# Causal gated convolution block, squared-ReLU MLP and final RMS norm, fp32

A Trainium2 kernel in Tile, and a series of changes to it. Each change is traced through the code, then its result is given.

The kernel runs one layer on 512 tokens: an RMS norm, a gated input projection, a 31-tap depthwise convolution, a layer norm with SiLU, an output projection, a second RMS norm, a squared-ReLU MLP and a final RMS norm. `Stream` loads weight chunks ahead of use and splits each into a high and a low F32R part, and `mm3` adds three matmuls per product into PSUM. Vector, Scalar and GpSimd share the splits, taps and sums, and the second MLP matrix, apart from its last 512 rows, is applied through seven block products per column half of each group. Tiles come from pools whose tags each share a fixed number of slots; a tile takes a slot at its first write and frees it after its last access. Dependencies between tiles order the engines, and several stretches keep code order under `tc.manual_schedule()`.

## The inputs

The reference program's inputs, by name, type and shape:

~~~text
x: float32 [1, 512, 2048]
norm1_g: float32 [1, 2048]
norm2_g: float32 [1, 2048]
mlp_w1: float32 [1, 2048, 8192]
mlp_w2: float32 [1, 8192, 2048]
cc_w_in: float32 [1, 2048, 4096]
cc_b_in: float32 [1, 4096]
cc_dw: float32 [1, 31, 2048]
cc_dw_b: float32 [1, 2048]
cc_ln_g: float32 [1, 2048]
cc_ln_b: float32 [1, 2048]
cc_w_out: float32 [1, 2048, 2048]
cc_b_out: float32 [1, 2048]
rw_mu: float32 [0, 6, 2048]
rw_w_rkv: float32 [0, 3, 2048, 2048]
rw_w0: float32 [0, 2048]
rw_w1: float32 [0, 2048, 96]
rw_w2: float32 [0, 96, 2048]
rw_a0: float32 [0, 2048]
rw_a1: float32 [0, 2048, 96]
rw_a2: float32 [0, 96, 2048]
rw_g1: float32 [0, 2048, 256]
rw_g2: float32 [0, 256, 2048]
rw_k_k: float32 [0, 2048]
rw_k_a: float32 [0, 2048]
rw_r_k: float32 [0, 32, 64]
rw_gn_g: float32 [0, 2048]
rw_gn_b: float32 [0, 2048]
rw_w_o: float32 [0, 2048, 2048]
sc_w_in: float32 [0, 2048, 6144]
sc_conv_w: float32 [0, 3, 2048]
sc_w_out: float32 [0, 2048, 2048]
fx_w_qkvf: float32 [0, 2048, 6160]
fx_b_f: float32 [0, 16]
fx_w_o: float32 [0, 2048, 2048]
final_g: float32 [2048]
~~~

## The kernel

This version passes the check below.

~~~python
from contextlib import ExitStack
import numpy as np
import concourse.bacc as bacc
import concourse.bass as bass
import concourse.tile as tile
from concourse import mybir
from concourse._compat import with_exitstack
from concourse.bass_utils import run_bass_kernel_spmd
from concourse.masks import make_identity
F32 = mybir.dt.float32
F32R = mybir.dt.float32r
AF = mybir.ActivationFunctionType
ALU = mybir.AluOpType
PSUM = bass.MemoryType.PSUM
P = 128
T = 512
D = 2048
FF = 8192
NT = D // P
NTOK = T // P
KC = 31
LN_EPS = 1e-5
RMS_EPS = 1e-6
GROUP = 8
NG = FF // P // GROUP
POOL_TAPS = 6
LAST_POOL = 8
PE_TAPS = (12, 10)
ACT_TAPS = (7, 3)
GATE_A = 15
GATE_B = 5
B_STEPS = (3, 2)
B_ACT = (1, 1)
B_PE = (4, 5)
B_SUMS = (2, 11, 13, 14)
B_DONE = 11
B_FROM = (6, 2)
C_EMIT = (3, 4, 8, 9)
AHEAD_OUT = (7, 9, 10, 11)
FIRST_POOL = 7
ADD_X = "ggvgvgggggvgggvg"
SQ_X = "avaavaavaavaavaa"
LO_W0 = "vvvvgvgg"
LO_A = "ggggvvgggvvvgvgg"
LO_B = "gvgvgvgvgvgvgvgv"
LO_C = "vvvg"
BLOCKS = ("11", "12", "21", "22")
LOADS = {"P1": ("11",), "P2": ("21",), "P3": (), "P4": (), "P5": ("12",), "P6": ("22",), "P7": ()}
ORDER = [("P1", 0), ("P5", 0), ("P2", 0), ("P1", 1), ("P5", 1), ("P2", 1), ("P6", 0), ("P6", 1), ("P3", 0), ("P3", 1),
         ("P7", 0), ("P7", 1), ("P4", 0), ("P4", 1)]
LEFT = {"P1": 0, "P7": 1, "P4": 2, "P2": 3, "P5": 4, "P6": 5, "P3": 6}
LATE = ("P1", "P5", "P2")
BANK = {"P1": "X", "P6": "X", "P7": "X", "P4": "X", "P5": "Y", "P3": "Y", "P2": "Z"}
READS = {"P1": "11", "P6": "12", "P7": "22", "P4": "21", "P5": "22", "P3": "12", "P2": "11"}
OPENS = ("P1", "P5", "P2")
V_G1, V_G2, V_BV, V_BG, V_DWB, V_LNG, V_LNB, V_BOUT = (16 * i for i in range(8))
V_DW = 128
V_END = V_DW + KC * NT
HT = T // 2
@with_exitstack
def trunk(ctx: ExitStack, tc: tile.TileContext, xT, vec, fg, w_in, w_out, w1, w2s, w2b, out):
    nc = tc.nc
    const = ctx.enter_context(tc.tile_pool(name="const", bufs=1))
    tmp = ctx.enter_context(tc.tile_pool(name="tmp", bufs=10))
    eps_rms = const.tile([P, 1], F32, name="eps_rms")
    root0 = const.tile([P, 1], F32, name="root0")
    shift = const.tile([P, T], F32, name="shift")
    big = ctx.enter_context(tc.tile_pool(name="big", bufs=16))
    wts = ctx.enter_context(tc.tile_pool(name="wts", bufs=4))
    front = ExitStack()
    early = front.enter_context(tc.tile_pool(name="early", bufs=1))
    psm = ctx.enter_context(tc.tile_pool(name="psm", bufs=6, space=PSUM))
    psx = ctx.enter_context(tc.tile_pool(name="psx", bufs=2, space=PSUM))
    def bank(tag="mm"):
        return (psm if tag == "mm" else psx).tile([P, 512], F32, tag=tag, name=tag)
    def engine(letter):
        return nc.vector if letter == "v" else nc.gpsimd
    class Plain:
        def __init__(self, src, eng):
            self.src, self.eng = src, eng
        def load(self):
            pass
        def make(self, hi, lo, cut=None):
            raw = wts.tile([P, 1024], F32, tag="raw", name="raw", bufs=4)
            for sl in (slice(0, cut), slice(cut, 1024)) if cut else (slice(0, 1024),):
                nc.sync.dma_start(out=raw[:, sl], in_=self.src[:, sl])
                nc.scalar.copy(out=hi[:, sl], in_=raw[:, sl])
                (nc.vector if sl.stop == cut else self.eng).tensor_tensor(out=lo[:, sl], in0=raw[:, sl], in1=hi[:, sl].bitcast(F32), op=ALU.subtract)
    class Sums:
        def __init__(self, src):
            self.src = src
            self.raw = {}
        def get(self, b, hs):
            if (b, hs) not in self.raw:
                pool, tag, n = (wts, "raw", 4) if b[1] == "2" else (mlp[0], "rb", 5)
                t = pool.tile([P, 1024], F32, tag=tag, name=f"b{b}", bufs=n)
                nc.sync.dma_start(out=t, in_=self.src[BLOCKS.index(b), hs])
                self.raw[b, hs] = t
            return self.raw[b, hs]
    class Factor:
        def __init__(self, sums, product, hs):
            self.sums, self.product, self.hs = sums, product, hs
        def load(self):
            for b in LOADS[self.product]:
                self.sums.get(b, self.hs)
        def make(self, hi, lo):
            b11, b12, b21, b22 = (self.sums.raw.get((b, self.hs)) for b in BLOCKS)
            sub = ALU.subtract
            if self.product == "P1":
                s = b11
            elif self.product == "P2":
                s = b21
            elif self.product == "P3":
                s = b22
            elif self.product == "P5":
                s = b11
                nc.gpsimd.tensor_tensor(out=s, in0=b12, in1=b11, op=sub)
            elif self.product == "P6":
                s = b11
                nc.gpsimd.tensor_tensor(out=s, in0=b22, in1=b11, op=sub)
            elif self.product == "P7":
                s = b12
                nc.gpsimd.tensor_tensor(out=s, in0=b22, in1=b12, op=sub)
            else:
                s = b11
                nc.gpsimd.tensor_tensor(out=s, in0=b21, in1=b11, op=sub)
            nc.scalar.copy(out=hi, in_=s)
            for sl in (slice(0, 512), slice(512, 1024)):
                st = bank("ax")
                nc.scalar.copy(out=st, in_=hi[:, sl].bitcast(F32))
                nc.vector.tensor_tensor(out=lo[:, sl], in0=s[:, sl], in1=st, op=sub)
    class Stream:
        AHEAD = 4
        LOAD = 2
        def __init__(self, items):
            self.items = items
            self.made = []
        def emit(self, cut=None):
            i = len(self.made)
            for x in self.items[i : i + self.LOAD + 1]:
                x.load()
            hi = wts.tile([P, 1024], F32R, tag="wh", name="wh")
            lo = wts.tile([P, 1024], F32R, tag="wl", name="wl")
            self.items[i].make(hi, lo, **({"cut": cut} if cut else {}))
            self.made.append((hi, lo))
        def get(self, i):
            while len(self.made) < min(i + 1 + self.AHEAD, len(self.items)):
                self.emit()
            return self.made[i]
    items = []
    for j in range(NT):
        items += [Plain(w_in[j, c], engine(LO_W0[4 * j + c]) if j < 2 else nc.gpsimd) for c in range(4)]
    for q in range(4):
        items += [Plain(w_out[q, c], nc.gpsimd) for c in range(0 if q else 4, 8)]
    for g in range(NG):
        items += [Plain(w1[g * GROUP + f, c], nc.gpsimd if c else nc.vector) for f in range(GROUP) for c in range(2)]
        if g < NG - 1:
            for q in range(2):
                sums = Sums(w2s[g, q])
                items += [Factor(sums, *x) for x in ORDER]
        else:
            for q in range(2):
                sums = Sums(w2s[g, q])
                items += [Factor(sums, x, 0) for x, hs in ORDER if hs == 0]
    stream = Stream(items)
    cursor = [0]
    mlp = [None]
    def chunk():
        got = stream.get(cursor[0])
        cursor[0] += 1
        return got
    v = early.tile([P, V_END], F32, name="v")
    nc.scalar.dma_start(out=v[:, :V_DW], in_=vec[:, :V_DW])
    def col(base, j):
        return v[:, base + j : base + j + 1]
    ident = early.tile([P, P], F32, name="ident")
    ones = early.tile([P, 1], F32, name="ones")
    nc.vector.memset(ones, 1.0)
    mean1 = early.tile([P, P], F32, name="mean1")
    nc.vector.memset(mean1, 1.0 / P)
    nc.vector.memset(eps_rms, RMS_EPS)
    nc.scalar.activation(out=root0, in_=eps_rms, func=AF.Sqrt)
    NU = 3
    us = [early.tile([P, KC - 1 + T], F32, name=f"u{i}") for i in range(NU)]
    for u in us:
        nc.vector.memset(u[:, : KC - 1], 0.0)
    def inv_sqrt(var, eps_tile, eps, n):
        s = tmp.tile([P, n], F32, tag="st", name="s")
        nc.scalar.activation(out=s, in_=var, func=AF.Sqrt, bias=eps_tile, scale=1.0)
        y = tmp.tile([P, n], F32, tag="st", name="y")
        nc.vector.reciprocal(out=y, in_=s)
        ve = tmp.tile([P, n], F32, tag="st", name="ve")
        nc.vector.tensor_scalar(out=ve, in0=var, scalar1=eps, scalar2=-0.5, op0=ALU.add, op1=ALU.mult)
        yy = tmp.tile([P, n], F32, tag="st", name="yy")
        nc.vector.tensor_tensor(out=yy, in0=y, in1=y, op=ALU.mult)
        nc.vector.tensor_tensor(out=yy, in0=yy, in1=ve, op=ALU.mult)
        r = tmp.tile([P, n], F32, tag="st", name="r")
        nc.vector.scalar_tensor_tensor(out=r, in0=yy, scalar=1.5, in1=y, op0=ALU.add, op1=ALU.mult)
        return r
    def col_sums(dst, acc):
        for b in range(NTOK):
            nc.tensor.matmul(out=dst[:, b : b + 1], lhsT=acc[:, b * P : (b + 1) * P], rhs=ones, start=True, stop=True)
    def spread(cols):
        ps = bank("ax")
        for b in range(NTOK):
            nc.tensor.matmul(out=ps[:, b * P : (b + 1) * P], lhsT=cols[:, b : b + 1].broadcast_to([P, P]), rhs=ident, start=True, stop=True)
        return ps
    def split_scaled(src, g, name):
        hi = big.tile([P, T], F32R, tag="hh", name=f"{name}h")
        lo = big.tile([P, T], F32R, tag="hl", name=f"{name}l")
        nc.scalar.activation(out=hi, in_=src, func=AF.Copy, scale=g)
        nc.vector.scalar_tensor_tensor(out=lo, in0=src, scalar=g, in1=hi.bitcast(F32), op0=ALU.mult, op1=ALU.subtract)
        return hi, lo
    def mm3(ps, w, x, first, last, **how):
        (wh, wl), (xh, xl) = w, x
        nc.tensor.matmul(out=ps, lhsT=wh, rhs=xh, start=first, stop=False, **how)
        nc.tensor.matmul(out=ps, lhsT=wh, rhs=xl, start=False, stop=False, **how)
        nc.tensor.matmul(out=ps, lhsT=wl, rhs=xh, start=False, stop=last, **how)
    acc1 = early.tile([P, T], F32, name="acc1")
    acc2 = early.tile([P, T], F32, name="acc2")
    xt = [early.tile([P, T], F32, tag="xa", bufs=16, name=f"xt{k}") for k in range(NT)]
    h = [None] * NT
    pvg = [None] * NT
    def in_chunk(j, c):
        if c == 0:
            pvg[j] = (bank(), bank())
        w = chunk()
        for i in range(4):
            in_tile(j, 4 * c + i, w)
    def in_tile(j, k, w):
        wh, wl = w
        for o, ps in zip((0, P), pvg[j]):
            sl = slice(k % 4 * 2 * P + o, k % 4 * 2 * P + o + P)
            mm3(ps, (wh[:, sl], wl[:, sl]), h[k], k == 0, k == NT - 1)
    gated = {}
    def gate(j):
        pv, pg = pvg[j]
        tg = early.tile([P, T], F32, tag="t", name="tg", bufs=4)
        nc.vector.tensor_tensor(out=tg, in0=row1, in1=pg, op=ALU.mult)
        tv = early.tile([P, T], F32, tag="t", name="tv", bufs=4)
        nc.vector.tensor_tensor(out=tv, in0=row1, in1=pv, op=ALU.mult)
        sig = early.tile([P, T], F32, tag="t", name="sig", bufs=4)
        nc.scalar.activation(out=sig, in_=tg, func=AF.Sigmoid, bias=col(V_BG, j))
        gated[j] = (tv, sig)
    def glu(j):
        pv, sig = gated[j]
        nc.vector.scalar_tensor_tensor(out=us[j % NU][:, KC - 1 :], in0=pv, scalar=col(V_BV, j), in1=sig, op0=ALU.add, op1=ALU.mult)
    def conv(j, pool_taps):
        u = us[j % NU]
        dj = big.tile([P, T], F32, tag="da", name=f"d{j}")
        def tap(k):
            return u[:, k : k + T], v[:, V_DW + j * KC + k : V_DW + j * KC + k + 1]
        pacc = None
        for k in range(pool_taps):
            a, w = tap(k)
            prod = early.tile([P, T], F32, tag="prod", name="prod", bufs=3)
            nc.scalar.activation(out=prod, in_=a, func=AF.Copy, scale=w)
            if k == 0:
                if j == 0:
                    first = prod
                    continue
                first = shift
            if pacc is None:
                pacc = early.tile([P, T], F32, tag="pacc", name="pacc", bufs=2)
                nc.gpsimd.tensor_tensor(out=pacc, in0=prod, in1=first, op=ALU.subtract if k == 0 else ALU.add)
            else:
                nc.gpsimd.tensor_tensor(out=pacc, in0=pacc, in1=prod, op=ALU.add)
        ca = [bank("ax"), bank("ax")]
        for n, k in enumerate(range(pool_taps, KC)):
            c = ca[n % 2]
            o = c if k < KC - 1 else dj
            a, w = tap(k)
            if n == 0:
                nc.vector.tensor_scalar(out=o, in0=a, scalar1=w, scalar2=col(V_DWB, j), op0=ALU.mult, op1=ALU.add)
            elif n == 1:
                nc.vector.tensor_scalar(out=o, in0=a, scalar1=w, scalar2=None, op0=ALU.mult)
            else:
                nc.vector.scalar_tensor_tensor(out=o, in0=a, scalar=w, in1=c, op0=ALU.mult, op1=ALU.add)
            if k == KC - 4:
                nc.vector.tensor_tensor(out=c, in0=c, in1=pacc, op=ALU.add)
            yield
        d.append(dj)
        nc.vector.tensor_tensor(out=dj, in0=dj, in1=ca[1 - n % 2], op=ALU.add)
    def sums(j):
        dj = d[j]
        if j == 0:
            ps = bank("ax")
            nc.tensor.matmul(out=ps, lhsT=mean1, rhs=dj, start=True, stop=True)
            nc.scalar.copy(out=shift, in_=ps)
            nc.vector.tensor_tensor(out=dj, in0=dj, in1=shift, op=ALU.subtract)
            nc.gpsimd.tensor_copy(out=acc1, in_=dj)
            nc.scalar.activation(out=acc2, in_=dj, func=AF.Square)
        else:
            nc.gpsimd.tensor_tensor(out=acc1, in0=acc1, in1=dj, op=ALU.add)
            sq = early.tile([P, T], F32, tag="t", name="sq", bufs=4)
            nc.scalar.activation(out=sq, in_=dj, func=AF.Square)
            nc.gpsimd.tensor_tensor(out=acc2, in0=acc2, in1=sq, op=ALU.add)
    def run(gen):
        for _ in gen:
            pass
    d = []
    make_identity(nc, ident)
    sums_on = [(nc.gpsimd, acc1) if c == "g" else (nc.vector, acc2) for c in ADD_X]
    with tc.manual_schedule():
        begun = set()
        pending = None
        def add(item):
            eng, acc, sq = item
            if sq is not acc:
                eng.tensor_tensor(out=acc, in0=acc, in1=sq, op=ALU.add)
        stream.AHEAD = 0
        for k in range(NT):
            nc.sync.dma_start(out=xt[k], in_=xT[:, k, :])
            if k % 4 == 1 and k > 1:
                stream.emit()
            h[k] = split_scaled(xt[k], col(V_G1, k), "x")
            if k == 0:
                stream.emit(cut=256)
            if pending:
                add(pending)
            eng, acc = sums_on[k]
            first = id(acc) not in begun
            begun.add(id(acc))
            sq = acc if first else early.tile([P, T], F32, tag="t", name="sq", bufs=4)
            if SQ_X[k] == "a":
                nc.scalar.activation(out=sq, in_=xt[k], func=AF.Square)
            else:
                nc.vector.tensor_tensor(out=sq, in0=xt[k], in1=xt[k], op=ALU.mult)
            pending = (eng, acc, sq)
        add(pending)
        if len(begun) > 1:
            nc.vector.tensor_tensor(out=acc1, in0=acc1, in1=acc2, op=ALU.add)
        nc.sync.dma_start(out=v[:, V_DW:], in_=vec[:, V_DW:])
        w0 = [chunk() for _ in range(4)]
        pvg[0] = (bank(), bank())
        for k in range(NT):
            in_tile(0, k, w0[k // 4])
            if k % 4 == 3:
                stream.emit()
        w1 = [chunk() for _ in range(4)]
        pvg[1] = (bank(), bank())
        st = bank("ax")
        col_sums(st, acc1)
        ms = tmp.tile([P, NTOK], F32, tag="st", name="ms")
        nc.vector.tensor_scalar(out=ms, in0=st[:, :NTOK], scalar1=1.0 / D, scalar2=None, op0=ALU.mult)
        r = inv_sqrt(ms, eps_rms, RMS_EPS, NTOK)
        in_tile(1, 0, w1[0])
        row1 = early.tile([P, T], F32, tag="row", name="row1", bufs=2)
        nc.scalar.copy(out=row1, in_=spread(r))
        for k in range(1, NT):
            in_tile(1, k, w1[k // 4])
        stream.AHEAD = 4
    for _ in range(4):
        stream.emit()
    gate(0)
    glu(0)
    run(conv(0, FIRST_POOL))
    wo = {}
    def out_ahead(c):
        raw = wts.tile([P, 1024], F32, tag="raw", name="raw", bufs=4)
        nc.sync.dma_start(out=raw, in_=w_out[0, c])
        for i in range(2):
            r = raw[:, i * 512 : (i + 1) * 512]
            hi = early.tile([P, 512], F32R, tag="xa", bufs=16, name="oh")
            lo = early.tile([P, 512], F32R, tag="xa", bufs=16, name="ol")
            nc.scalar.copy(out=hi, in_=r)
            engine(LO_C[c]).tensor_tensor(out=lo, in0=r, in1=hi.bitcast(F32), op=ALU.subtract)
            wo[2 * c + i] = (hi, lo)
    j = NT - 1
    diags = early.tile([P, max(*PE_TAPS, 1), P], F32, tag="dg", name="dg", bufs=1)
    for n in range(max(PE_TAPS)):
        k = KC - 1 - n
        nc.scalar.activation(out=diags[:, n, :], in_=ident, func=AF.Copy, scale=v[:, V_DW + j * KC + k : V_DW + j * KC + k + 1])
    for j in range(1, NT - 1):
        for c in range(4 if j > 1 else 0):
            in_chunk(j, c)
        if j in AHEAD_OUT:
            out_ahead(AHEAD_OUT.index(j))
        gate(j)
        sums(j - 1)
        glu(j)
        if j < NT - 2:
            run(conv(j, POOL_TAPS))
    j = NT - 1
    H = T // 2
    u = us[j % NU]
    dl = big.tile([P, T], F32, tag="da", name="dl")
    held = None
    class Half:
        def __init__(self, s):
            self.s = s
            self.sl = slice(s * H, (s + 1) * H)
            self.nv, self.np = ACT_TAPS[s], PE_TAPS[s]
        def tap(self, k):
            o = self.s * H + k
            return u[:, o : o + H], v[:, V_DW + j * KC + k : V_DW + j * KC + k + 1]
        def project(self, c):
            if c == 0:
                self.pv, self.pg = bank(), bank()
            wh, wl = held[c]
            for i in range(4):
                k = 4 * c + i
                x = (h[k][0][:, self.sl], h[k][1][:, self.sl])
                for o, ps in ((0, self.pv), (P, self.pg)):
                    sl = slice(i * 2 * P + o, i * 2 * P + o + P)
                    mm3(ps[:, :H], (wh[:, sl], wl[:, sl]), x, k == 0, k == NT - 1)
        def gate(self):
            tg = early.tile([P, H], F32, tag="t", name="tg", bufs=4)
            nc.vector.tensor_tensor(out=tg, in0=row1[:, self.sl], in1=self.pg[:, :H], op=ALU.mult)
            sig = early.tile([P, H], F32, tag="t", name="sig", bufs=4)
            nc.scalar.activation(out=sig, in_=tg, func=AF.Sigmoid, bias=col(V_BG, j))
            tv = early.tile([P, H], F32, tag="t", name="tv", bufs=4)
            nc.vector.tensor_tensor(out=tv, in0=row1[:, self.sl], in1=self.pv[:, :H], op=ALU.mult)
            nc.vector.scalar_tensor_tensor(out=u[:, KC - 1 + self.s * H : KC - 1 + (self.s + 1) * H], in0=tv,
                                           scalar=col(V_BV, j), in1=sig, op0=ALU.add, op1=ALU.mult)
        def act_taps(self, lo, hi):
            for k in range(lo, hi):
                a, w = self.tap(k)
                prod = early.tile([P, H], F32, tag="prod", name="prod", bufs=3)
                nc.scalar.activation(out=prod, in_=a, func=AF.Copy, scale=w)
                if k == 0:
                    self.pacc = early.tile([P, H], F32, tag="pah", name="pah", bufs=2)
                    nc.gpsimd.tensor_tensor(out=self.pacc, in0=prod, in1=shift[:, self.sl], op=ALU.subtract)
                else:
                    nc.gpsimd.tensor_tensor(out=self.pacc, in0=self.pacc, in1=prod, op=ALU.add)
        def pe_taps(self, lo, hi):
            if lo == 0:
                self.pe = bank()
            for n in range(lo, hi):
                nc.tensor.matmul(out=self.pe[:, :H], lhsT=diags[:, n, :], rhs=self.tap(KC - 1 - n)[0], start=n == 0, stop=n == self.np - 1)
        def dve_taps(self):
            dj = dl[:, self.sl]
            ca = [bank("ax")[:, :H], dj]
            end = KC - self.np
            for n, k in enumerate(range(self.nv, end)):
                c = ca[n % 2]
                a, w = self.tap(k)
                o = c
                if n == 0:
                    nc.vector.tensor_scalar(out=o, in0=a, scalar1=w, scalar2=col(V_DWB, j), op0=ALU.mult, op1=ALU.add)
                elif n == 1 and self.s:
                    nc.vector.tensor_scalar(out=o, in0=a, scalar1=w, scalar2=None, op0=ALU.mult)
                else:
                    nc.vector.scalar_tensor_tensor(out=o, in0=a, scalar=w, in1=self.pacc if n == 1 else c, op0=ALU.mult, op1=ALU.add)
                yield
            nc.vector.tensor_tensor(out=dj, in0=dj, in1=ca[0], op=ALU.add)
            yield
            if self.s:
                nc.vector.tensor_tensor(out=dj, in0=dj, in1=self.pacc, op=ALU.add)
                yield
            if self.np:
                nc.vector.tensor_tensor(out=dj, in0=dj, in1=self.pe[:, :H], op=ALU.add)
        def cols(self, base, src, first, last):
            for b in range(2):
                o = b * P + (self.s * H if src.shape[-1] == T else 0)
                nc.tensor.matmul(out=self.st[:, base + b : base + b + 1], lhsT=src[:, o : o + P], rhs=ones,
                                 start=first and b == 0, stop=last and b == 1)
        def base_sums(self):
            self.st = bank()
            self.cols(0, acc1, True, False)
            self.cols(2, acc2, False, False)
        def square(self):
            self.sq = early.tile([P, H], F32, tag="t", name="sq", bufs=4)
            nc.scalar.activation(out=self.sq, in_=dl[:, self.sl], func=AF.Square)
        def small(self, name):
            return tmp.tile([P, 2], F32, tag="st", name=name)
        def moments(self):
            m2 = tmp.tile([P, 4], F32, tag="st", name="m2")
            nc.vector.tensor_scalar(out=m2, in0=self.st[:, :4], scalar1=1.0 / D, scalar2=None, op0=ALU.mult)
            self.m, e2 = m2[:, :2], m2[:, 2:]
            var = self.small("var")
            nc.vector.tensor_tensor(out=var, in0=self.m, in1=self.m, op=ALU.mult)
            nc.vector.tensor_tensor(out=var, in0=e2, in1=var, op=ALU.subtract)
            self.var = self.small("var")
            nc.vector.tensor_scalar(out=self.var, in0=var, scalar1=0.0, scalar2=LN_EPS, op0=ALU.max, op1=ALU.add)
            self.root = self.small("root")
            nc.scalar.activation(out=self.root, in_=self.var, func=AF.Sqrt)
        def rstd(self):
            y = self.small("y")
            nc.vector.reciprocal(out=y, in_=self.root)
            yy = self.small("yy")
            nc.vector.tensor_tensor(out=yy, in0=y, in1=y, op=ALU.mult)
            nc.vector.scalar_tensor_tensor(out=yy, in0=yy, scalar=-0.5, in1=self.var, op0=ALU.mult, op1=ALU.mult)
            r = self.small("r")
            nc.vector.scalar_tensor_tensor(out=r, in0=yy, scalar=1.5, in1=y, op0=ALU.add, op1=ALU.mult)
            return r
        def put(self, i, cols):
            if i == 0:
                self.rows = bank("ax")
            for b in range(2):
                o = i * H + b * P
                nc.tensor.matmul(out=self.rows[:, o : o + P], lhsT=cols[:, b : b + 1].broadcast_to([P, P]), rhs=ident, start=True, stop=True)
            if i == 0:
                self.mean = early.tile([P, H], F32, tag="row", name="mean", bufs=2)
                nc.scalar.copy(out=self.mean, in_=self.rows[:, :H])
    vs = []
    class Norm:
        def __init__(self, k, halves, lo_eng):
            if len(vs) == k:
                vs.append((big.tile([P, T], F32R, tag="hh", name="vh"), big.tile([P, T], F32R, tag="hl", name="vl")))
            self.k, self.halves, self.lo_eng = k, halves, lo_eng
            sl = slice(halves[0].sl.start, halves[-1].sl.stop)
            self.hi, self.lo = (x[:, sl] for x in vs[k])
            self.d = d[k][:, sl]
        def centre(self):
            for x in self.halves:
                dx = d[self.k][:, x.sl]
                nc.vector.tensor_tensor(out=dx, in0=dx, in1=x.mean, op=ALU.subtract)
        def scale(self):
            for x in self.halves:
                dx = d[self.k][:, x.sl]
                nc.vector.tensor_tensor(out=dx, in0=dx, in1=x.rows[:, H:], op=ALU.mult)
            self.v = early.tile([P, H * len(self.halves)], F32, tag="t", name="vj", bufs=4)
            nc.scalar.activation(out=self.v, in_=self.d, func=AF.Silu, scale=col(V_LNG, self.k), bias=col(V_LNB, self.k))
            nc.scalar.copy(out=self.hi, in_=self.v)
        def rest(self):
            self.lo_eng.tensor_tensor(out=self.lo, in0=self.v, in1=self.hi.bitcast(F32), op=ALU.subtract)
    def pipeline(norms, after):
        for i, x in enumerate(norms):
            if i == 0:
                x.centre()
            if i + 1 < len(norms):
                norms[i + 1].centre()
            x.scale()
            if i:
                norms[i - 1].rest()
                after(i - 1)
        x.rest()
        after(i)
    def out_mm(ps, w, k, sl, first, last):
        wh, wl = w
        hi, lo = vs[k]
        for a, x in ((wh, hi), (wl, hi), (wh, lo)):
            for n in range(4):
                wsl = slice(n * P, (n + 1) * P)
                nc.tensor.matmul(out=ps[n][:, sl], lhsT=a[:, wsl], rhs=x[:, sl], start=first and a is wh and x is hi, stop=last and x is lo)
    with tc.manual_schedule():
        stream.AHEAD = 0
        held = [chunk() for _ in range(4)]
        A, B = Half(0), Half(1)
        c14 = conv(NT - 2, LAST_POOL)
        for c in range(4):
            A.project(c)
        for _ in range(GATE_A):
            next(c14)
        A.gate()
        A.act_taps(0, A.nv)
        run(c14)
        for c in range(4):
            B.project(c)
        ta, tb = A.dve_taps(), B.dve_taps()
        for _ in range(GATE_B):
            next(ta)
        B.gate()
        sums(NT - 2)
        bact = list(range(B.nv))
        def b_act(n):
            while bact and n:
                k = bact.pop(0)
                B.act_taps(k, k + 1)
                n -= 1
        def b_steps(n):
            for _ in range(n):
                next(tb, None)
        A.pe_taps(0, A.np)
        A.base_sums()
        B.pe_taps(0, B_PE[0])
        run(ta)
        d.append(dl)
        A.square()
        A.cols(0, dl, False, False)
        A.cols(2, A.sq, False, True)
        b_steps(B_STEPS[0])
        A.moments()
        A.put(0, A.m)
        b_act(B_ACT[0])
        B.pe_taps(B_PE[0], B_PE[1])
        A.put(1, A.rstd())
        B.pe_taps(B_PE[1], B.np)
        ps = [bank() for _ in range(4)]
        def during_a(k):
            if k >= B_FROM[0]:
                b_act(B_ACT[1])
            for _ in range(C_EMIT.count(k)):
                stream.emit()
            if k == B_DONE:
                b_act(B.nv)
                run(tb)
                B.square()
            elif k >= B_FROM[1]:
                b_steps(B_STEPS[1])
        pipeline([Norm(k, (A,), engine(LO_A[k])) for k in range(NT)], during_a)
        for i in range(4):
            c4 = chunk()
            for n in range(2):
                wo[8 + 2 * i + n] = tuple(x[:, n * 512 : (n + 1) * 512] for x in c4)
        for k in range(NT):
            out_mm(ps, wo[k], k, A.sl, k == 0, False)
            if k == B_SUMS[0]:
                B.base_sums()
            if k == B_SUMS[1]:
                B.cols(0, dl, False, False)
                B.cols(2, B.sq, False, True)
                B.moments()
            if k == B_SUMS[2]:
                B.put(0, B.m)
            if k == B_SUMS[3]:
                B.put(1, B.rstd())
        xr = []
        def after_b(k):
            out_mm(ps, wo[k], k, B.sl, False, k == NT - 1)
            if k < 8:
                for i in (2 * k, 2 * k + 1):
                    xr.append(early.tile([P, T], F32, tag="xa", bufs=16, name=f"xr{i}"))
                    nc.sync.dma_start(out=xr[i], in_=xT[:, i, :])
        pipeline([Norm(k, (B,), engine(LO_B[k])) for k in range(NT)], after_b)
        for _ in range(4):
            stream.emit()
    xt = xr
    stream.AHEAD = 4
    h2 = [None] * NT
    for q in range(4):
        if q:
            ps = [bank() for _ in range(4)]
            for c in range(8):
                w = chunk()
                for i in range(2):
                    k = 2 * c + i
                    out_mm(ps, [x[:, i * 512 : (i + 1) * 512] for x in w], k, slice(0, T), k == 0, k == NT - 1)
        for n in range(4):
            j = 4 * q + n
            nc.vector.scalar_tensor_tensor(out=xt[j], in0=ps[n], scalar=col(V_BOUT, j), in1=xt[j], op0=ALU.add, op1=ALU.add)
            if j == 0:
                nc.scalar.activation(out=acc1, in_=xt[j], func=AF.Square)
            else:
                sq = early.tile([P, T], F32, tag="t", name="sq", bufs=4)
                nc.scalar.activation(out=sq, in_=xt[j], func=AF.Square)
                nc.gpsimd.tensor_tensor(out=acc1, in0=acc1, in1=sq, op=ALU.add)
    for j in range(NT):
        h2[j] = split_scaled(xt[j], col(V_G2, j), "y")
    acc = []
    row2 = None
    for g in range(NG):
        last = g == NG - 1
        a = []
        for f in range(GROUP):
            ps = bank()
            for c in range(2):
                wh, wl = chunk()
                for i in range(8):
                    k = 8 * c + i
                    sl = slice(i * P, (i + 1) * P)
                    mm3(ps, (wh[:, sl], wl[:, sl]), h2[k], k == 0, k == NT - 1)
            if row2 is None:
                st = bank("ax")
                col_sums(st, acc1)
                ms = tmp.tile([P, NTOK], F32, tag="st", name="ms")
                nc.vector.tensor_scalar(out=ms, in0=st[:, :NTOK], scalar1=1.0 / D, scalar2=None, op0=ALU.mult)
                r2 = spread(inv_sqrt(ms, eps_rms, RMS_EPS, NTOK))
                row2 = shift
                nc.scalar.copy(out=row2, in_=r2)
                for b in range(NTOK):
                    for n in range(4):
                        x2 = big.tile([P, 512], F32, tag="da", name=f"x2_{b}_{n}")
                        pt = bank("ax")
                        for i in range(4):
                            nc.tensor.transpose(out=pt[:, i * P : (i + 1) * P], in_=xt[4 * n + i][:, b * P : (b + 1) * P], identity=ident)
                        nc.scalar.copy(out=x2, in_=pt)
                        acc.append(x2)
                front.close()
                mlp[0] = ctx.enter_context(tc.tile_pool(name="mlp", bufs=4, reuse_waits="tile"))
            if f % 2 == 0:
                hi = mlp[0].tile([P, 7 * HT], F32R, tag="ah", name="ah")
                lo = mlp[0].tile([P, 7 * HT], F32R, tag="al", name="al")
                four = mlp[0].tile([P, 4 * HT], F32, tag="rb", name="four", bufs=5)
                a.append((hi, lo))
            here = four[:, f % 2 * T :][:, :T]
            nc.vector.scalar_tensor_tensor(out=here, in0=ps, scalar=0.0, in1=row2, op0=ALU.max, op1=ALU.mult)
            nc.scalar.activation(out=here, in_=here, func=AF.Square)
            def split(x, at):
                sl = slice(at * HT, at * HT + x.shape[-1])
                nc.scalar.copy(out=hi[:, sl], in_=x)
                nc.vector.tensor_tensor(out=lo[:, sl], in0=x, in1=hi[:, sl].bitcast(F32), op=ALU.subtract)
            a21, a11, a22, a12 = (four[:, i * HT : (i + 1) * HT] for i in range(4))
            if last and f >= GROUP // 2:
                split(here, f % 2 * 2)
            elif f % 2 == 0:
                sums = mlp[0].tile([P, 4 * HT], F32, tag="rb", name="sums", bufs=5)
                s3, s1, s2, s4 = (sums[:, i * HT : (i + 1) * HT] for i in range(4))
                split(a11, 0)
                nc.vector.tensor_tensor(out=s3, in0=a11, in1=a21, op=ALU.subtract)
                split(s3, 1)
            else:
                nc.vector.tensor_tensor(out=s1, in0=a21, in1=a22, op=ALU.add)
                split(four[:, 2 * HT :], 2)
                nc.vector.tensor_tensor(out=s2, in0=s1, in1=a11, op=ALU.subtract)
                nc.vector.tensor_tensor(out=s4, in0=a12, in1=s2, op=ALU.subtract)
                split(sums[:, HT:], 4)
        def seven(q):
            banks = {}
            def part(product, hs, i, w):
                x = BANK[product]
                if x not in banks:
                    banks[x] = [bank(), bank()]
                sl = slice(i * 512, (i + 1) * 512)
                end = hs == halves - 1 and i == 1
                for s in range(2):
                    o = LEFT[product] * HT + s * P
                    left = tuple(y[:, o : o + P] for y in a[2 * hs + i])
                    mm3(banks[x][s], left, tuple(y[:, sl] for y in w), product in OPENS and hs == 0 and i == 0, end, skip_group_check=True)
                if end:
                    row, col = (int(y) - 1 for y in READS[product])
                    for s in range(2):
                        x2 = acc[((2 if row == 0 else 0) + s) * 4 + 2 * q + col]
                        nc.vector.tensor_tensor(out=x2, in0=x2, in1=banks[x][s], op=ALU.add)
            halves = 1 if last else 2
            late = []
            for product, hs in ORDER:
                if hs == halves:
                    continue
                w = chunk()
                part(product, hs, 0, w)
                late.append((product, hs, 1, w))
                if not (hs == 1 and product in LATE[:-1]):
                    for x in late:
                        part(*x)
                    late = []
        if not last:
            for q in range(2):
                seven(q)
            continue
        wl2 = [[None] * 4 for _ in range(4)]
        for q in range(2):
            seven(q)
            for n in (2 * q, 2 * q + 1):
                for m in range(4):
                    raw = wts.tile([P, 1024], F32, tag="raw", name="raw", bufs=4)
                    nc.sync.dma_start(out=raw[:, :512], in_=w2b[n, m])
                    wh = big.tile([P, 512], F32R, tag="hh", name="w2h")
                    wl = big.tile([P, 512], F32R, tag="hl", name="w2l")
                    nc.scalar.copy(out=wh, in_=raw[:, :512])
                    engine("vg"[m % 2]).tensor_tensor(out=wl, in0=raw[:, :512], in1=wh.bitcast(F32), op=ALU.subtract)
                    wl2[n][m] = (wh, wl)
        a = [tuple(y[:, f % 2 * T :][:, :T] for y in a[f // 2]) for f in range(GROUP // 2, GROUP)]
    fgt = []
    for i in range(2):
        t = wts.tile([P, 1024], F32, tag="raw", name="fgt", bufs=4)
        nc.scalar.dma_start(out=t, in_=fg[i * 1024 : (i + 1) * 1024].partition_broadcast(P))
        fgt += [t[:, :512], t[:, 512:]]
    for b in range(NTOK):
        bl = slice(b * P, (b + 1) * P)
        ss = tmp.tile([P, 5], F32, tag="st", name="ss")
        pieces = [slice(n * 512, (n + 1) * 512) for n in range(4)]
        if b == NTOK - 1:
            pieces[3:] = [slice(1536, 1792), slice(1792, D)]
        xs = []
        for i, cs in enumerate(pieces):
            n = cs.start // 512
            ws = slice(cs.start - n * 512, cs.stop - n * 512)
            ps = bank()[:, : cs.stop - cs.start]
            for kk in range(4):
                ak = a[kk]
                wh, wl = wl2[kk][n]
                mm3(ps, (ak[0][:, bl], ak[1][:, bl]), (wh[:, ws], wl[:, ws]), kk == 0, kk == 3)
            x3 = acc[b * 4 + n][:, ws]
            nc.vector.tensor_tensor(out=x3, in0=x3, in1=ps, op=ALU.add)
            sq = mlp[0].tile([P, 1024], F32, tag="rb", name="sq", bufs=5)
            nc.scalar.activation(out=sq[:, : cs.stop - cs.start], in_=x3, func=AF.Square, accum_out=ss[:, i : i + 1])
            if i < len(pieces) - 1:
                nc.gpsimd.tensor_tensor(out=x3, in0=x3, in1=fgt[n][:, ws], op=ALU.mult)
            xs.append(x3)
        total, root, y, ve, r = (tmp.tile([P, 1], F32, tag="st", name=f"r{i}") for i in range(5))
        with tc.manual_schedule():
            nc.vector.tensor_reduce(out=total, in_=ss[:, : len(xs)], axis=mybir.AxisListType.X, op=ALU.add)
            nc.scalar.activation(out=root, in_=total, func=AF.Sqrt, bias=eps_rms, scale=1.0 / D)
            nc.vector.tensor_scalar(out=ve, in0=total, scalar1=-0.5 / D, scalar2=-0.5 * RMS_EPS, op0=ALU.mult, op1=ALU.add)
            nc.vector.tensor_tensor(out=x3, in0=x3, in1=fgt[n][:, ws], op=ALU.mult)
            nc.vector.reciprocal(out=y, in_=root)
            nc.vector.scalar_tensor_tensor(out=ve, in0=y, scalar=ve, in1=y, op0=ALU.mult, op1=ALU.mult)
            nc.vector.scalar_tensor_tensor(out=r, in0=ve, scalar=1.5, in1=y, op0=ALU.add, op1=ALU.mult)
            for x3, cs in reversed(list(zip(xs, pieces))):
                nc.vector.tensor_scalar(out=x3, in0=x3, scalar1=r, scalar2=None, op0=ALU.mult)
                nc.sync.dma_start(out=out[bl, cs], in_=x3)
def _c(a):
    return np.ascontiguousarray(a)
def kernel(x, norm1_g, norm2_g, mlp_w1, mlp_w2, cc_w_in, cc_b_in, cc_dw, cc_dw_b, cc_ln_g, cc_ln_b,
           cc_w_out, cc_b_out, final_g, **unused):
    x, norm1_g, norm2_g, mlp_w1, mlp_w2, cc_w_in, cc_b_in, cc_dw, cc_dw_b, cc_ln_g, cc_ln_b, cc_w_out, cc_b_out, final_g = (
        np.asarray(a) for a in (x, norm1_g, norm2_g, mlp_w1, mlp_w2, cc_w_in, cc_b_in, cc_dw, cc_dw_b, cc_ln_g, cc_ln_b,
                                cc_w_out, cc_b_out, final_g))
    def cols(a):
        return a.reshape(NT, P).T
    arrays = {}
    arrays["xT"] = _c(x[0].T.reshape(NT, P, T).transpose(1, 0, 2))
    dw = cc_dw[0].T.reshape(NT, P, KC).transpose(1, 0, 2).reshape(P, NT * KC)
    arrays["vec"] = _c(np.concatenate([
        cols(norm1_g[0]), cols(norm2_g[0]), cols(cc_b_in[0, :D]), cols(cc_b_in[0, D:]), cols(cc_dw_b[0]),
        cols(cc_ln_g[0]), cols(cc_ln_b[0]), cols(cc_b_out[0]), dw], axis=1))
    arrays["fg"] = _c(final_g)
    wi = cc_w_in[0].reshape(4, 4, P, 2, NT, P)
    arrays["w_in"] = _c(wi.transpose(4, 0, 2, 1, 3, 5).reshape(NT, 4, P, 1024))
    wo = cc_w_out[0].reshape(8, 2, P, 4, 512)
    arrays["w_out"] = _c(wo.transpose(3, 0, 2, 1, 4).reshape(4, 8, P, 1024))
    a1 = mlp_w1[0].reshape(2, 8, P, FF // P, P)
    arrays["w1"] = _c(a1.transpose(3, 0, 2, 1, 4).reshape(FF // P, 2, P, 1024))
    a2 = mlp_w2[0].reshape(NG, 2, 2, 2, P, 2, 2, 512)
    arrays["w2s"] = _c(a2.transpose(0, 5, 3, 6, 1, 4, 2, 7).reshape(NG, 2, 4, 2, P, 1024))
    arrays["w2b"] = _c(mlp_w2[0][-4 * P:].reshape(4, P, 4, 512).transpose(0, 2, 1, 3))
    nc = bacc.Bacc("TRN2", target_bir_lowering=False, num_devices=1, dynamic_dma_scratch_size=1024)
    args = [nc.dram_tensor(f"in_{n}", a.shape, mybir.dt.from_np(a.dtype), kind="ExternalInput").ap() for n, a in arrays.items()]
    out = nc.dram_tensor("out_0", (T, D), F32, kind="ExternalOutput").ap()
    with tile.TileContext(nc) as tc:
        trunk(tc, *args, out)
    r = run_bass_kernel_spmd(nc, [{f"in_{n}": a for n, a in arrays.items()}], core_ids=[0])
    return r.results[0]["out_0"].reshape(1, T, D)
~~~

## The check

Each version is built for the chip and then run in the instruction-level simulator with its race detector on. The run must end, and the outputs must be finite and agree with the reference within bounds. A version can fail by a data race (a PSUM bank conflict among them), a semaphore race, a deadlock, NaN or inf, wrong values, a read of memory that it has not written, or a refusal by the build. The simulator fills memory that was never written with NaN and refuses most reads of bytes that still belong to an earlier tile. Tile gives a tile its slot at its first write; tiles of one tag take their slots in the order in which the code first writes them, while other ready work may be reordered; a deadlock over slots is found when the kernel is built.

## Change 1, to the kernel above

~~~diff
--- before.py
+++ after.py
@@ -61,12 +61,14 @@
 def trunk(ctx: ExitStack, tc: tile.TileContext, xT, vec, fg, w_in, w_out, w1, w2s, w2b, out):
     nc = tc.nc
     const = ctx.enter_context(tc.tile_pool(name="const", bufs=1))
-    tmp = ctx.enter_context(tc.tile_pool(name="tmp", bufs=10))
     eps_rms = const.tile([P, 1], F32, name="eps_rms")
     root0 = const.tile([P, 1], F32, name="root0")
+    const.tile([P, 72], F32, name="fill")
     shift = const.tile([P, T], F32, name="shift")
     big = ctx.enter_context(tc.tile_pool(name="big", bufs=16))
     wts = ctx.enter_context(tc.tile_pool(name="wts", bufs=4))
+    tmp = ctx.enter_context(tc.tile_pool(name="tmp", bufs=2))
+    tmp.tile([P, 32], F32, tag="fill", name="fill", bufs=1)
     front = ExitStack()
     early = front.enter_context(tc.tile_pool(name="early", bufs=1))
     psm = ctx.enter_context(tc.tile_pool(name="psm", bufs=6, space=PSUM))
@@ -185,16 +187,16 @@
     for u in us:
         nc.vector.memset(u[:, : KC - 1], 0.0)
     def inv_sqrt(var, eps_tile, eps, n):
-        s = tmp.tile([P, n], F32, tag="st", name="s")
+        s = tmp.tile([P, n], F32, tag="st", name="s", bufs=12)
         nc.scalar.activation(out=s, in_=var, func=AF.Sqrt, bias=eps_tile, scale=1.0)
-        y = tmp.tile([P, n], F32, tag="st", name="y")
+        y = tmp.tile([P, n], F32, tag="st", name="y", bufs=12)
         nc.vector.reciprocal(out=y, in_=s)
-        ve = tmp.tile([P, n], F32, tag="st", name="ve")
+        ve = tmp.tile([P, n], F32, tag="st", name="ve", bufs=12)
         nc.vector.tensor_scalar(out=ve, in0=var, scalar1=eps, scalar2=-0.5, op0=ALU.add, op1=ALU.mult)
-        yy = tmp.tile([P, n], F32, tag="st", name="yy")
+        yy = tmp.tile([P, n], F32, tag="st", name="yy", bufs=12)
         nc.vector.tensor_tensor(out=yy, in0=y, in1=y, op=ALU.mult)
         nc.vector.tensor_tensor(out=yy, in0=yy, in1=ve, op=ALU.mult)
-        r = tmp.tile([P, n], F32, tag="st", name="r")
+        r = tmp.tile([P, n], F32, tag="st", name="r", bufs=12)
         nc.vector.scalar_tensor_tensor(out=r, in0=yy, scalar=1.5, in1=y, op0=ALU.add, op1=ALU.mult)
         return r
     def col_sums(dst, acc):
@@ -341,7 +343,7 @@
         pvg[1] = (bank(), bank())
         st = bank("ax")
         col_sums(st, acc1)
-        ms = tmp.tile([P, NTOK], F32, tag="st", name="ms")
+        ms = tmp.tile([P, NTOK], F32, tag="st", name="ms", bufs=12)
         nc.vector.tensor_scalar(out=ms, in0=st[:, :NTOK], scalar1=1.0 / D, scalar2=None, op0=ALU.mult)
         r = inv_sqrt(ms, eps_rms, RMS_EPS, NTOK)
         in_tile(1, 0, w1[0])
@@ -654,7 +656,7 @@
             if row2 is None:
                 st = bank("ax")
                 col_sums(st, acc1)
-                ms = tmp.tile([P, NTOK], F32, tag="st", name="ms")
+                ms = tmp.tile([P, NTOK], F32, tag="st", name="ms", bufs=12)
                 nc.vector.tensor_scalar(out=ms, in0=st[:, :NTOK], scalar1=1.0 / D, scalar2=None, op0=ALU.mult)
                 r2 = spread(inv_sqrt(ms, eps_rms, RMS_EPS, NTOK))
                 row2 = shift
~~~

The change moves `tmp` behind `wts` with a default of two slots, adds two unwritten `fill` tiles, and passes `bufs=12` to the `st` tiles of `inv_sqrt` and both `ms`. Two things are to be checked: whether the `st` tiles in `small`, `moments` and the output loop share a slot count covering those live together, and whether the pools fit SBUF with the `fill` tiles.

`tmp` is now opened with `bufs=2`, and a `tile()` call that names no `bufs` takes that count. The first `st` tiles made are `ms` and, inside `inv_sqrt`, `s`, `y`, `ve`, `yy` and `r`, all with `bufs=12`. The next are made in `A.moments()`, which begins `m2 = tmp.tile([P, 4], F32, tag="st", name="m2")`: same pool, same tag, count 2.

Tiles of one tag share one set of slots, so a tag can have only one count. `st` is claimed with 12 and then with 2, and the build stops at `m2`. `small`, `ss` and the five tiles of the output loop hold the same conflict, but their calls come after this one.

The pools themselves fit. With tiles rounded to 32 bytes per partition, `const` takes 2,400, `tmp` 512, `big` 98,304, `wts` 49,152 and the larger of `early` and `mlp` 77,824. That is 228,192, plus 1,024 of DMA scratch, under the 229,376 that the Trainium skill's SBUF page gives. The slot count alone breaks the version.

Verdict: the build refuses it.

Result: the version was refused by the build.

~~~text
AssertionError: In a pool, same tags must have the same bufs, align_bytes and offset, but bufs 2 != 12 or align_bytes 32 != 32 or offset None != None for st
  line 815, in kernel: trunk(tc, *args, out)
  line 576, in trunk: A.moments()
  line 470, in moments: m2 = tmp.tile([P, 4], F32, tag="st", name="m2")
~~~

## Change 2, to the kernel above

~~~diff
--- before.py
+++ after.py
@@ -61,12 +61,14 @@
 def trunk(ctx: ExitStack, tc: tile.TileContext, xT, vec, fg, w_in, w_out, w1, w2s, w2b, out):
     nc = tc.nc
     const = ctx.enter_context(tc.tile_pool(name="const", bufs=1))
-    tmp = ctx.enter_context(tc.tile_pool(name="tmp", bufs=10))
     eps_rms = const.tile([P, 1], F32, name="eps_rms")
     root0 = const.tile([P, 1], F32, name="root0")
+    const.tile([P, 72], F32, name="fill")
     shift = const.tile([P, T], F32, name="shift")
     big = ctx.enter_context(tc.tile_pool(name="big", bufs=16))
     wts = ctx.enter_context(tc.tile_pool(name="wts", bufs=4))
+    tmp = ctx.enter_context(tc.tile_pool(name="tmp", bufs=2))
+    tmp.tile([P, 32], F32, tag="fill", name="fill", bufs=1)
     front = ExitStack()
     early = front.enter_context(tc.tile_pool(name="early", bufs=1))
     psm = ctx.enter_context(tc.tile_pool(name="psm", bufs=6, space=PSUM))
@@ -185,16 +187,16 @@
     for u in us:
         nc.vector.memset(u[:, : KC - 1], 0.0)
     def inv_sqrt(var, eps_tile, eps, n):
-        s = tmp.tile([P, n], F32, tag="st", name="s")
+        s = tmp.tile([P, n], F32, tag="st", name="s", bufs=12)
         nc.scalar.activation(out=s, in_=var, func=AF.Sqrt, bias=eps_tile, scale=1.0)
-        y = tmp.tile([P, n], F32, tag="st", name="y")
+        y = tmp.tile([P, n], F32, tag="st", name="y", bufs=12)
         nc.vector.reciprocal(out=y, in_=s)
-        ve = tmp.tile([P, n], F32, tag="st", name="ve")
+        ve = tmp.tile([P, n], F32, tag="st", name="ve", bufs=12)
         nc.vector.tensor_scalar(out=ve, in0=var, scalar1=eps, scalar2=-0.5, op0=ALU.add, op1=ALU.mult)
-        yy = tmp.tile([P, n], F32, tag="st", name="yy")
+        yy = tmp.tile([P, n], F32, tag="st", name="yy", bufs=12)
         nc.vector.tensor_tensor(out=yy, in0=y, in1=y, op=ALU.mult)
         nc.vector.tensor_tensor(out=yy, in0=yy, in1=ve, op=ALU.mult)
-        r = tmp.tile([P, n], F32, tag="st", name="r")
+        r = tmp.tile([P, n], F32, tag="st", name="r", bufs=12)
         nc.vector.scalar_tensor_tensor(out=r, in0=yy, scalar=1.5, in1=y, op0=ALU.add, op1=ALU.mult)
         return r
     def col_sums(dst, acc):
@@ -341,7 +343,7 @@
         pvg[1] = (bank(), bank())
         st = bank("ax")
         col_sums(st, acc1)
-        ms = tmp.tile([P, NTOK], F32, tag="st", name="ms")
+        ms = tmp.tile([P, NTOK], F32, tag="st", name="ms", bufs=12)
         nc.vector.tensor_scalar(out=ms, in0=st[:, :NTOK], scalar1=1.0 / D, scalar2=None, op0=ALU.mult)
         r = inv_sqrt(ms, eps_rms, RMS_EPS, NTOK)
         in_tile(1, 0, w1[0])
@@ -463,9 +465,9 @@
             self.sq = early.tile([P, H], F32, tag="t", name="sq", bufs=4)
             nc.scalar.activation(out=self.sq, in_=dl[:, self.sl], func=AF.Square)
         def small(self, name):
-            return tmp.tile([P, 2], F32, tag="st", name=name)
+            return tmp.tile([P, 2], F32, tag="st", name=name, bufs=12)
         def moments(self):
-            m2 = tmp.tile([P, 4], F32, tag="st", name="m2")
+            m2 = tmp.tile([P, 4], F32, tag="st", name="m2", bufs=12)
             nc.vector.tensor_scalar(out=m2, in0=self.st[:, :4], scalar1=1.0 / D, scalar2=None, op0=ALU.mult)
             self.m, e2 = m2[:, :2], m2[:, 2:]
             var = self.small("var")
@@ -654,7 +656,7 @@
             if row2 is None:
                 st = bank("ax")
                 col_sums(st, acc1)
-                ms = tmp.tile([P, NTOK], F32, tag="st", name="ms")
+                ms = tmp.tile([P, NTOK], F32, tag="st", name="ms", bufs=12)
                 nc.vector.tensor_scalar(out=ms, in0=st[:, :NTOK], scalar1=1.0 / D, scalar2=None, op0=ALU.mult)
                 r2 = spread(inv_sqrt(ms, eps_rms, RMS_EPS, NTOK))
                 row2 = shift
@@ -749,7 +751,7 @@
         fgt += [t[:, :512], t[:, 512:]]
     for b in range(NTOK):
         bl = slice(b * P, (b + 1) * P)
-        ss = tmp.tile([P, 5], F32, tag="st", name="ss")
+        ss = tmp.tile([P, 5], F32, tag="st", name="ss", bufs=12)
         pieces = [slice(n * 512, (n + 1) * 512) for n in range(4)]
         if b == NTOK - 1:
             pieces[3:] = [slice(1536, 1792), slice(1792, D)]
@@ -769,7 +771,7 @@
             if i < len(pieces) - 1:
                 nc.gpsimd.tensor_tensor(out=x3, in0=x3, in1=fgt[n][:, ws], op=ALU.mult)
             xs.append(x3)
-        total, root, y, ve, r = (tmp.tile([P, 1], F32, tag="st", name=f"r{i}") for i in range(5))
+        total, root, y, ve, r = (tmp.tile([P, 1], F32, tag="st", name=f"r{i}", bufs=12) for i in range(5))
         with tc.manual_schedule():
             nc.vector.tensor_reduce(out=total, in_=ss[:, : len(xs)], axis=mybir.AxisListType.X, op=ALU.add)
             nc.scalar.activation(out=root, in_=total, func=AF.Sqrt, bias=eps_rms, scale=1.0 / D)
~~~

The change moves `tmp` behind `wts` with a default of two slots, adds two unwritten `fill` tiles, and passes `bufs=12` at the `st` tiles, the closing loop's five included. Two things are to be checked: whether every `st` allocation names the same count and that count covers the tiles live together, and whether the `fill` tiles, never written or read, leave the other tiles' placement valid.

The calls with tag `st` are the two `ms`, five in `inv_sqrt`, `small`, `m2`, `ss` and the five of the closing loop, and each now names `bufs=12`. The default of 2 applies to none of them, so the tag has one count. The tiles come in groups: `ms` with five from `inv_sqrt` make six, a half makes seven, a closing pass makes `ss` and five. No reader of a group's tiles needs an `st` tile of a later group, and first writes keep code order. A group of at most seven therefore drains within twelve slots, and a later tile waits only on work that can finish; the kernel above passes with ten slots for the same tiles.

Neither `fill` tile is written or read, so no unwritten bytes are fetched. They count 288 bytes in `const` and 128 in `tmp`. Per partition `const` takes 2,400, `tmp` 512, `big` 98,304, `wts` 49,152, and `mlp`, opened after `front.close()` frees the smaller `early`, 77,824. The sum is 228,192; with 1,024 of DMA scratch it is 229,216, inside the 224 KiB (229,376) that the Trainium skill's SBUF page states.

Verdict: it passes the check.

Result: the version passed the check.

## Change 3, on top of change 2

~~~diff
--- before.py
+++ after.py
@@ -94,8 +94,8 @@
             self.raw = {}
         def get(self, b, hs):
             if (b, hs) not in self.raw:
-                pool, tag, n = (wts, "raw", 4) if b[1] == "2" else (mlp[0], "rb", 5)
-                t = pool.tile([P, 1024], F32, tag=tag, name=f"b{b}", bufs=n)
+                pool, tag = (wts, "raw") if b[1] == "2" else (mlp[0], "rb")
+                t = pool.tile([P, 1024], F32, tag=tag, name=f"b{b}", bufs=4)
                 nc.sync.dma_start(out=t, in_=self.src[BLOCKS.index(b), hs])
                 self.raw[b, hs] = t
             return self.raw[b, hs]
@@ -674,7 +674,7 @@
             if f % 2 == 0:
                 hi = mlp[0].tile([P, 7 * HT], F32R, tag="ah", name="ah")
                 lo = mlp[0].tile([P, 7 * HT], F32R, tag="al", name="al")
-                four = mlp[0].tile([P, 4 * HT], F32, tag="rb", name="four", bufs=5)
+                four = mlp[0].tile([P, 4 * HT], F32, tag="rb", name="four")
                 a.append((hi, lo))
             here = four[:, f % 2 * T :][:, :T]
             nc.vector.scalar_tensor_tensor(out=here, in0=ps, scalar=0.0, in1=row2, op0=ALU.max, op1=ALU.mult)
@@ -687,7 +687,7 @@
             if last and f >= GROUP // 2:
                 split(here, f % 2 * 2)
             elif f % 2 == 0:
-                sums = mlp[0].tile([P, 4 * HT], F32, tag="rb", name="sums", bufs=5)
+                sums = mlp[0].tile([P, 4 * HT], F32, tag="rb", name="sums")
                 s3, s1, s2, s4 = (sums[:, i * HT : (i + 1) * HT] for i in range(4))
                 split(a11, 0)
                 nc.vector.tensor_tensor(out=s3, in0=a11, in1=a21, op=ALU.subtract)
@@ -766,7 +766,7 @@
                 mm3(ps, (ak[0][:, bl], ak[1][:, bl]), (wh[:, ws], wl[:, ws]), kk == 0, kk == 3)
             x3 = acc[b * 4 + n][:, ws]
             nc.vector.tensor_tensor(out=x3, in0=x3, in1=ps, op=ALU.add)
-            sq = mlp[0].tile([P, 1024], F32, tag="rb", name="sq", bufs=5)
+            sq = mlp[0].tile([P, 1024], F32, tag="rb", name="sq")
             nc.scalar.activation(out=sq[:, : cs.stop - cs.start], in_=x3, func=AF.Square, accum_out=ss[:, i : i + 1])
             if i < len(pieces) - 1:
                 nc.gpsimd.tensor_tensor(out=x3, in0=x3, in1=fgt[n][:, ws], op=ALU.mult)
~~~

The change gives tag `rb` of the `mlp` pool four slots instead of five, at `Sums.get`, `four`, `sums` and the closing `sq`. Two things are to be checked: whether `b11` and `b21` tiles loaded ahead by `stream` can always get slots while `four` and `sums` are live, and whether each `rb` tile's last reader can run without waiting on a later `rb` tile.

Number a group's stream items from 0: 0 to 15 are `w1`, 16 is P1 with `hs` 0, 18 P2/0, 19 P1/1, 21 P2/1, 22 P6/0, 28 P4/0, 29 P4/1. `get(i)` makes items through i+4, and `emit` loads two further. So `b11` of half 0 is loaded in `f` 5, `b21` of half 0 and `b11` of half 1 before the `four` of `f` 6, and `b21` of half 1 only in `f` 7. The `rb` order is b11/0, b21/0, b11/1, `four`, `sums`, b21/1. The first four fill all four slots in group 0, so `sums` has none and b21/1 stands behind it.

The holders cannot leave. `four` is read by the subtraction that writes `s3` into `sums`. b11/0 and b21/0 are last read by P4/0, b11/1 by P4/1.

P4/0 overwrites `b11`, so it follows P6/0's copy of it into `hi`. That `wh` tile is first written after P2/1's, whose copy reads b21/1; P4/1 follows P6/1 likewise. b21/1 waits for `sums`, `sums` for a holder, and every holder for `sums` or b21/1.

Verdict: it deadlocks.

Result: the version deadlocked.

~~~text
DeadlockException: Deadlock detected!
Tile b12_5962 (needed by I-5963, InstDMACopy from kernel.py::99) is waiting for a slot of tag 'raw' of pool 'wts' (bufs=4); all of that tag's slots are held by b12_5543, b12_5668, b22_5747, b22_5773.
Tile sums_5661 (needed by I-5664, InstTensorTensor from kernel.py::693) is waiting for a slot of tag 'rb' of pool 'mlp' (bufs=4); all of that tag's slots are held by b11_5511, b11_5620, b21_5585, four_5658.
If the tiles on a line above must be live at the same time, raise bufs= for their tag or give some of them another tag.
  line 814, in kernel: with tile.TileContext(nc) as tc:
~~~
